# A change to a kernel

A Trainium2 kernel in raw Bass. Each change is traced through the code before it is run; then its result is given, and at the end why.

## The inputs

From the reference program:

~~~python
D_MODEL = 1024
BATCH = 1
SEQ = 256
DEPTH = 2
DEC_BATCH = 1
DEC_SEQ = 32
PAST_LEN = 128
CHUNK = 64
EPS = 1e-6
ROPE_THETA = 10000.0
NEG = -1e30
A_HEADS = 8
A_KV_HEADS = 2
A_GROUP = A_HEADS // A_KV_HEADS
A_HEAD_DIM = 64
WINDOW = 128
WIN_CHUNKS = WINDOW // CHUNK
A_SCALE = A_HEAD_DIM ** -0.5
B_HEADS = 8
B_NOPE = 64
B_ROPE = 32
B_V = 64
B_QK = B_NOPE + B_ROPE
Q_LORA = 256
KV_LORA = 128
B_SCALE = B_QK ** -0.5
Q_BLOCK = 128
MIX_WIDTH = A_HEADS * A_HEAD_DIM + B_HEADS * B_V
S0 = A_HEADS * A_HEAD_DIM
S1 = S0 + A_KV_HEADS * A_HEAD_DIM
S2 = S1 + A_KV_HEADS * A_HEAD_DIM
S3 = S2 + Q_LORA
S4 = S3 + KV_LORA
IN_WIDTH = S4 + B_ROPE
D_FF = 2816
N_EXPERTS = 8
TOP_K = 2
N_DENSE = (DEPTH + 1) // 2
N_MOE = DEPTH // 2
kernel_name = 'hybrid_swa_sink_mla_streaming_step'
~~~

The reference program's inputs, by name, type and shape:

~~~text
x_prompt: float32 [1, 256, 1024]
x_sample: float32 [1, 32, 1024]
cache_swa_k: float32 [2, 1, 128, 2, 64]
cache_swa_v: float32 [2, 1, 128, 2, 64]
cache_mla_ckv: float32 [2, 1, 128, 128]
cache_mla_krope: float32 [2, 1, 128, 32]
ln_attn: float32 [2, 1024]
w_in: float32 [2, 1024, 1184]
a_q_norm: float32 [2, 64]
a_k_norm: float32 [2, 64]
a_sinks: float32 [2, 8]
b_cq_norm: float32 [2, 256]
b_w_uq: float32 [2, 256, 768]
b_ckv_norm: float32 [2, 128]
b_w_ukv: float32 [2, 128, 1024]
b_qn_norm: float32 [2, 64]
b_qr_norm: float32 [2, 32]
b_kn_norm: float32 [2, 64]
b_kr_norm: float32 [2, 32]
w_o: float32 [2, 1024, 1024]
ln_ffn: float32 [2, 1024]
ffn_w_gate: float32 [1, 1024, 2816]
ffn_w_up: float32 [1, 1024, 2816]
ffn_w_down: float32 [1, 2816, 1024]
moe_router: float32 [1, 1024, 8]
moe_w_gate: float32 [1, 8, 1024, 2816]
moe_w_up: float32 [1, 8, 1024, 2816]
moe_w_down: float32 [1, 8, 2816, 1024]
~~~

## The kernel

This version passes the check below. Parts that the changes do not touch are left out, as marked.

~~~python
from contextlib import ExitStack
import concourse.bass as bass
from concourse import mybir
F32 = mybir.dt.float32
F32R = mybir.dt.float32r
I32 = mybir.dt.int32
U32 = mybir.dt.uint32
ALU = mybir.AluOpType
ACT = mybir.ActivationFunctionType
AX_X = mybir.AxisListType.X
P = 128
D = 1024
KD = D // P
SEQ, DEC = 256, 32
TOK = SEQ + DEC
ROWS = [P, P, DEC]
TOFF = [0, P, 2 * P]
CHUNK, WINDOW = 64, 128
HEADS, KVH, HD = 8, 2, 64
GRP = HEADS // KVH
NOPE, ROPE, VD, QK = 64, 32, 64, 96
QL, KL = 256, 128
S0, S1, S2 = HEADS * HD, HEADS * HD + KVH * HD, HEADS * HD + 2 * KVH * HD
S3, S4 = S2 + QL, S2 + QL + KL
IN_W = S4 + ROPE
DFF = 2816
FT = DFF // P
NE = 8
DEPTH = 2
EPS = 1e-6
A_SCALE, B_SCALE = HD ** -0.5, QK ** -0.5
KEYS = 4
KOFF = [0, 128, 256, 384]
NKEY = 416
KROWS = [P, P, P, DEC]
KT_OF_TILE = [0, 1, 3]
KEYS_OF = [(0, 1), (0, 2), (2, 4)]
SLOTS = P
ROUNDS = (TOK + SLOTS - 1) // SLOTS
NJ = NE * ROUNDS
CW = 512
CHUNKS = (DFF + CW - 1) // CW
WIDTH = [min(CW, DFF - CW * c) for c in range(CHUNKS)]
DW = 2 * P
DCH = DFF // DW
RING = 6
DENSE_PAIRS, MOE_PAIRS = 3, 4
SLOT_W = 2048
ABSENT = 1000.0
CONST = {}
# ... lines 51 to 56 left out
CONST_W = _at
GAIN = {}
# ... lines 59 to 63 left out
GAIN_W = _at
ITEMS = [("k", 2), ("k", 0), ("q", 0), ("k", 1), ("q", 1), ("q", 2), ("k", 3)]
GROUPS = [(typ, t, hg) for typ in "ab" for t in range(3) for hg in range(2)]
FRONT = [("za", 0), ("zc", 0), ("tc",), ("item", 0),
         ("za", 1), ("tq", 0), ("zc", 1), ("titem", 0), ("item", 1), ("item", 2),
         ("za", 2), ("tq", 1), ("titem", 1), ("zc", 2), ("titem", 2), ("item", 3), ("item", 4),
         ("tq", 2), ("titem", 3), ("titem", 4), ("item", 5), ("item", 6), ("titem", 5), ("titem", 6)]
STEPS = len(GROUPS) + 2
NEEDS = {g: [i for i, (kind, t) in enumerate(ITEMS) if (t == tile if kind == "q" else KEYS_OF[tile][0] <= t < KEYS_OF[tile][1])]
         for g, (typ, tile, _) in enumerate(GROUPS) if typ == "b"}
TO_STEP = [STEPS - 4, STEPS - 2, STEPS - 1]
DENSE = [(m, i) for i in range(DCH) for m in ("gate", "up")] + [("down", c, g) for c in range(2) for g in range(6)]
def weight_plan():
    plan = []
    for layer in range(DEPTH):
        plan += [("in", layer, c, h) for c in range(2) for h in range(2)] + [("in", layer, 2, 0)]
        plan += [("uq", layer)]
        plan += [None] * (-(len(plan) + 4) % RING)
        plan += [("wo", layer, c, h) for c in range(2) for h in range(2)]
        if layer == 0:
            plan += DENSE
            plan += [None] * (-len(plan) % RING)
    return plan
def expert_plan():
    order = []
    for c in range(CHUNKS + 2):
        if c < CHUNKS:
            order += [(m, c, h) for m in ("gate", "up") for h in range(2)]
        if c >= 2:
            order += [("down", c - 2, h) for h in range(2)]
    return order
def moe_events():
    at = {key: u for u, key in enumerate(expert_plan())}
    ev = {}
    def put(u, what, c=0):
        ev.setdefault(u, []).append((what, c))
    put(at["up", 0, 1] + MOE_PAIRS, "act", 0)
    put(at["up", 0, 1] + MOE_PAIRS + 1, "scatter")
    for c in range(1, CHUNKS):
        put(at["up", c, 1] + MOE_PAIRS, "act", c)
        if c == 1:
            put(at["up", 1, 1] + MOE_PAIRS, "slots")
        put((at["up", 1, 1] if c == 1 else at["down", c - 2, 1]) + MOE_PAIRS, "turned", c - 1)
    put(at["up", 2, 1] + MOE_PAIRS + 2, "picks")
    put(at["down", CHUNKS - 3, 1] + MOE_PAIRS + 1, "tokens")
    put(at["down", CHUNKS - 2, 1] + MOE_PAIRS, "turned", CHUNKS - 1)
    put(at["down", CHUNKS - 1, 1] + MOE_PAIRS, "output")
    return ev
def psum_plan():
    jobs = []
    for l in range(DEPTH):
        jobs += [("h", l, t) for t in range(3)]
        jobs += [(kind, l, *n) for kind, *n in FRONT]
        for g in range(STEPS):
            if g < len(GROUPS):
                jobs.append(("s", l, g))
            if 1 <= g <= len(GROUPS):
                jobs.append(("p", l, g - 1))
            if g >= 2:
                jobs.append(("o", l, g - 2))
            if g in TO_STEP:
                jobs.append(("to", l, TO_STEP.index(g)))
        for d in range(KD + 1):
            if d < KD:
                jobs.append(("wo", l, d))
            if d >= 1:
                jobs.append(("ty", l, d - 1))
        jobs += [("hf", l, t) for t in range(3)]
        if l == 0:
            jobs += [(m, i) for i in range(DCH) for m in ("gate", "up")]
            for c in range(2):
                jobs += [("dn", c, h) for h in range(2)]
                jobs += [("tz", d) for d in range(4 * c, 4 * c + 4)]
        else:
            jobs += [("router",), ("pos",)]
    return jobs
def build(nc, a, out, consts):
# ... lines 141 to 150 left out
    before = {}
# ... lines 152 to 158 left out
        if key is not None and key not in DENSE:
            tally[n % RING] += 1
            used_at[key] = tally[n % RING]
    EXPERT = expert_plan()
    unit = {key: u for u, key in enumerate(EXPERT)}
    MOE_EVENTS = moe_events()
# ... lines 165 to 167 left out
    with ExitStack() as ctx:
        def sb(name, shape, dt=F32):
            return ctx.enter_context(nc.sbuf_tensor(name, shape, dt))
        def sem(name):
            return ctx.enter_context(nc.semaphore(name))
# ... lines 173 to 176 left out
        ln_cols = sb("ln_cols", [P, 4 * KD])
        xres = sb("xres", [P, 3, D])
        ssx = sb("ssx", [P, 3])
        rtx = sb("rtx", [P, 3])
        rsx = sb("rsx", [P, 3])
        kc, vc, ckvc, krc = (sb("cache_" + n, [P, DEPTH, w]) for n, w in (("k", KVH * HD), ("v", KVH * HD), ("ckv", KL), ("kr", ROPE)))
        wr = sb("wr", [P, KD, NE])
# ... lines 184 to 192 left out
        def at(name, offset, shape, dt=F32):
            n = 1
            for s in shape[1:]:
                n *= s
            assert offset + n <= slab_w, (name, offset + n, slab_w)
            return nc.alloc_sbuf_tensor_at(name, shape, dt, offset=slab_at + 4 * offset)
        XN, HT = 0, 3 * D
        PHASE = HT + KD * TOK
# ... lines 201 to 205 left out
            def __init__(self, start):
                self.at = start
            def __call__(self, name, *shape, dt=F32):
                n = 1
                for s in shape:
                    n *= s
                start, self.at = self.at, self.at + (n + 7) // 8 * 8
                return at(name, start, [P, *shape], dt)
# ... lines 214 to 259 left out
        gate = carve("gate", 3, NJ + 1)
        posn = carve("posn", 3, NJ)
        possel = carve("possel", 3, NJ + 1)
# ... lines 263 to 266 left out
        pickT = carve("pickT", TOK, dt=F32R)
# ... lines 268 to 272 left out
        y_hi = carve("y_hi", D, dt=F32R)
        y_lo = carve("y_lo", D, dt=F32R)
        ps = ctx.enter_context(nc.psum_tensor("ps", [P, 8, 512], F32))
        loaded_x = sem("loaded_x")
        loaded_c = sem("loaded_c")
        loaded_ln = sem("loaded_ln")
        loaded_g = sem("loaded_g")
# ... lines 280 to 291 left out
        dve_step = sem("dve_step")
# ... lines 293 to 305 left out
        stored = sem("stored")
        hi_ready = sem("hi_ready")
        lo_ready = sem("lo_ready")
        pair_used = sem("pair_used")
# ... lines 310 to 318 left out
        gu_full = [sem("gu_full0"), sem("gu_full1")]
        silu_done = sem("silu_done")
        gu_free = [sem("gu_free0"), sem("gu_free1")]
# ... lines 322 to 328 left out
        y_free = sem("y_free")
        sc_full = sem("sc_full")
        sc_free = sem("sc_free")
        last_full = sem("last_full")
        moe_done = sem("moe_done")
        def C(name, rows=P):
            at, w = CONST[name]
            return cst[0:rows, at:at + w]
        def G(name, l, rows=P):
            at, w = GAIN[name]
            return gains[0:rows, l, at:at + w]
        def pair(key, rows=P):
            p = jobs[key] % 4
            return ps[0:rows, 2 * p:2 * p + 2, :].rearrange("p a b -> p (a b)")
        def slot(key, n, w):
            s = slot_of[key]
            return ring[:, s, 0:n * w].rearrange("p (n w) -> p n w", n=n)
        def wait_full(eng, key):
            eng.wait_ge(bank_full[jobs[key] % 4], jobs[key] // 4 + 1)
        def wait_out(eng, key):
            eng.wait_ge(bank_free[jobs[key] % 4], jobs[key] // 4 + 1)
        def wait_room(eng, key):
            if jobs[key] >= 4:
                eng.wait_ge(bank_free[jobs[key] % 4], jobs[key] // 4)
        def full(ins, key):
            ins.then_inc(bank_full[jobs[key] % 4], 1)
        def free(ins, key):
            ins.then_inc(bank_free[jobs[key] % 4], 1)
        def norm_no(l, w, t):
            return 3 * (2 * l + w) + t + 1
        def bc(v, n):
            return v.unsqueeze(2).to_broadcast([v.shape[0], v.shape[1], n])
        def bh(v, n):
            return v.unsqueeze(1).to_broadcast([v.shape[0], n, v.shape[1]])
        ND = len(DENSE)
# ... lines 364 to 369 left out
                unit_job[n] = ("dn", key[1], 1)
            else:
                down_used[n] = 5 * key[1] + key[2] + 1
        SC_BANKS = (0, 4, 2)
        DOWN_USED = 10
        def wait_pair(eng, n):
            m = n - DENSE_PAIRS
            if m >= 0:
                if m in unit_job:
                    wait_full(eng, unit_job[m])
                else:
                    eng.wait_ge(pair_used, down_used[m])
        def dense_size(key):
            return SLOT_W if key[0] != "down" or key[2] < 5 else SLOT_W // 2
        def moe_size(u):
            kind, c, h = EXPERT[u % len(EXPERT)]
            return 4 * WIDTH[c] if kind != "down" else WIDTH[c] // P // 2 * D
        GAINS_IN = 16 * len(GAIN) * DEPTH
        CACHES_IN = 16 * (1 + 4 * DEPTH)
# ... lines 389 to 412 left out
            def slot_room(key):
                if key in DENSE:
                    sp.wait_ge(lo_ready, DENSE.index(key) + 1)
                else:
                    sp.wait_ge(w_used[slot_of[key]], used_at[key])
# ... lines 418 to 428 left out
            def load_unit(u, e):
                kind, c, h = EXPERT[u]
                s = u % RING
                if kind != "down":
                    n, wd = 4, WIDTH[c]
                    src = a["moe_w_" + kind][0, bass.ds(e, 1)].rearrange("o (k p) n -> p (o k) n", p=P)[:, 4 * h:4 * h + 4, CW * c:CW * c + wd]
                else:
                    n, wd = WIDTH[c] // P // 2, D
                    k0 = 4 * c + n * h
                    src = a["moe_w_down"][0].rearrange("e (k p) n -> p (e k) n", p=P)[:, bass.ds(e * FT + k0, n), :]
                sp.dma_start(ring[:, s, 0:n * wd].rearrange("p (n w) -> p n w", n=n), src).then_inc(w_ready[s], 16)
# ... lines 440 to 442 left out
            def load_expert(j, e):
                after = sp.snap((e + 1) % NE)
                for u in range(RING, len(EXPERT) + RING):
                    sp.wait_ge(lo_ready, j * len(EXPERT) + (ND + u - RING + 1))
                    load_unit(u % len(EXPERT), e if u < len(EXPERT) else after)
# ... lines 448 to 456 left out
        def _(pool):
            pool.dma_start(wr[:, :, :], a["moe_router"][0].rearrange("(k p) e -> p k e", p=P)).then_inc(loaded_cache, 16)
            for l in range(DEPTH):
                pool.dma_start(kc[:, l, :], a["cache_swa_k"][l, 0].rearrange("s h d -> s (h d)")).then_inc(loaded_cache, 16)
                pool.dma_start(vc[:, l, :], a["cache_swa_v"][l, 0].rearrange("s h d -> s (h d)")).then_inc(loaded_cache, 16)
                pool.dma_start(ckvc[:, l, :], a["cache_mla_ckv"][l, 0]).then_inc(loaded_cache, 16)
                pool.dma_start(krc[:, l, :], a["cache_mla_krope"][l, 0]).then_inc(loaded_cache, 16)
            pool.wait_ge(loaded_g, GAINS_IN)
            pool.wait_ge(loaded_c, 16)
            for l in range(DEPTH):
                if l == 1:
                    wait_out(pool, ("to", 0, 2))
                for name, (rc, rsn, w) in rot.items():
                    cc = C("c64" if w == HD else "c32").rearrange("p (c w) -> p c w", c=2)
                    ss = C("s64" if w == HD else "s32").rearrange("p (c w) -> p c w", c=2)
                    g = G(name, l)
                    hw = w // 2
                    pool.tensor_tensor(rc[:, :, :], cc, bh(g, 2), ALU.mult)
                    pool.tensor_tensor(rsn[:, :, 0:hw], ss[:, :, 0:hw], bh(g[:, hw:w], 2), ALU.mult)
                    pool.tensor_tensor(rsn[:, :, hw:w], ss[:, :, hw:w], bh(g[:, 0:hw], 2), ALU.mult).then_inc(rot_ready, 1)
                pool.wait_ge(rows_ready, 3 * l + 3)
                for t in range(3):
                    rows = ROWS[t]
                    if t < 2:
                        o_c, o_r = out["ckv_p"][l, 0, t * P:(t + 1) * P, :], out["kr_p"][l, 0, t * P:(t + 1) * P, :]
                    else:
                        o_c, o_r = out["ckv_s"][l, 0], out["kr_s"][l, 0]
                    pool.dma_start(o_c, ckv[0:rows, t, :]).then_inc(stored, 16)
                    pool.dma_start(o_r, kr[0:rows, t, :]).then_inc(stored, 16)
                for t, o_k, o_v in ((1, out["k_p"], out["v_p"]), (2, out["k_s"], out["v_s"])):
                    rows = ROWS[t]
                    pool.dma_start(o_k[l, 0].rearrange("s h d -> s (h d)"), ka[0:rows, t, :]).then_inc(stored, 16)
                    pool.dma_start(o_v[l, 0].rearrange("s h d -> s (h d)"), v_sb[0:rows, t, :]).then_inc(stored, 16)
            pool.wait_ge(plan_ready, 1)
            rounds = pool.value_load(nround[0:1, 0:1], min_val=1, max_val=ROUNDS)
            surplus = [pool.snap(rounds * (NE * per_expert * 16) + 16 * (base_fills[s] + 1)) for s in range(MOE_PAIRS, RING)]
            pool.wait_ge(moe_done, 3)
            for t in range(2):
                pool.dma_start(out["y_p"][0, t * P:(t + 1) * P, :], xres[:, t, :]).then_inc(stored, 16)
            pool.dma_start(out["y_s"][0], xres[0:DEC, 2, :]).then_inc(stored, 16)
            pool.wait_ge(stored, 16 * (DEPTH * 10 + 3))
            for s, fills_ in zip(range(MOE_PAIRS, RING), surplus):
                pool.wait_ge(w_ready[s], fills_)
        @block.scalar
        def _(act):
            A = nc.scalar.activation
            act.dma_start(ln_rows[0:2 * KD, :], a["ln_attn"].rearrange("l (k p) -> (l k) p", p=P)).then_inc(loaded_ln, 16)
            act.dma_start(ln_rows[2 * KD:4 * KD, :], a["ln_ffn"].rearrange("l (k p) -> (l k) p", p=P)).then_inc(loaded_ln, 16)
            for l in range(DEPTH):
                for name, (at, w) in GAIN.items():
                    act.dma_start(gains[:, l, at:at + w], a[name][l:l + 1, :].to_broadcast([P, w])).then_inc(loaded_g, 16)
            def split_hi(src, n, hi, size):
                A(hi[:, 0:size], src[:, 0:size], ACT.Copy).then_inc(hi_ready, 1)
            def dense_hi_part(n):
                key = DENSE[n]
                act.wait_ge(w_ready[slot_of[key]], ready_at[key])
                wait_pair(act, n)
                split_hi(ring[:, slot_of[key], :], n, w_hi[n % DENSE_PAIRS], dense_size(key))
            def moe_hi_part(j, u, first=False):
                s = u % RING
                if first:
                    act.wait_ge(w_ready[s], 16 * (base_fills[s] + u // RING + 1))
                else:
                    act.wait_ge(w_ready[s], j * (16 * per_expert) + 16 * (base_fills[s] + u // RING + 1))
                    if u - MOE_PAIRS < len(EXPERT) - 1:
                        act.wait_ge(pair_used, j * (len(EXPERT) - 1) + (DOWN_USED + u - MOE_PAIRS + 1))
                    else:
                        act.wait_ge(y_full, j + 1)
                split_hi(ring[:, s, :], u, w_hi[u % MOE_PAIRS], moe_size(u))
            def norm(l, w):
                for t in range(3):
                    r = ROWS[t]
                    if w == 0 and l == 0:
                        act.wait_ge(loaded_x, 16 * 3)
                        act.wait_ge(loaded_c, 16)
                    elif w == 1:
                        wait_out(act, ("ty", l, KD - 1))
                    else:
                        wait_out(act, ("tz", KD - 1))
                    A(xn[0:r, t, :], xres[0:r, t, :], ACT.Square, accum_out=ssx[0:r, t:t + 1]).then_inc(sumsq_x, 1)
                for t in range(3):
                    r = ROWS[t]
                    act.wait_ge(sumsq_x, norm_no(l, w, t))
                    A(rtx[0:r, t:t + 1], ssx[0:r, t:t + 1], ACT.Sqrt, bias=C("eps", r), scale=1.0 / D).then_inc(root_x, 1)
            for l in range(DEPTH):
                norm(l, 0)
# ... lines 543 to 637 left out
                for d in range(KD):
# ... lines 639 to 641 left out
                    free(A(yT[:, 0, d % 2, :], pair(("wo", l, d))[:, 0:TOK], ACT.Copy), ("wo", l, d))
                    if d == 0:
                        act.wait_ge(stored, 16 * 10 * (l + 1))
                    if d >= 5 and l == 0:
                        dense_hi_part(d - 5)
                    elif d >= 5:
                        moe_hi_part(0, d - 5, first=True)
                norm(l, 1)
                if l == 1:
                    for u in range(3, MOE_PAIRS):
                        moe_hi_part(0, u, first=True)
                if l == 0:
                    wait_full(act, ("hf", 0, 2))
                    for t in range(3):
                        wait_out(act, ("hf", 0, t))
                        A(hT_hi[:, :, TOFF[t]:TOFF[t] + ROWS[t]], hT[:, :, TOFF[t]:TOFF[t] + ROWS[t]], ACT.Copy).then_inc(tok_hi, 1)
                    def activations(i):
                        b = i % 2
                        wait_full(act, ("gate", i))
                        if i >= 2:
                            wait_out(act, ("up", i - 2))
                        g = pair(("gate", i)).rearrange("p (f c) -> p f c", f=2)[:, :, 0:TOK]
                        free(A(sg[:, b, :, :], g, ACT.Silu), ("gate", i))
                    def act_high(i):
                        wait_out(act, ("up", i))
                        A(aT_hi[:, 2 * i:2 * i + 2, :], aa[:, i % 2, :, :], ACT.Copy).then_inc(dense_hi, 1)
                    def down_out(c):
                        for h in range(2):
                            wait_full(act, ("dn", c, h))
                            wait_full(act, ("tz", 2 * h + 1) if c else ("ty", 0, KD - 1))
                            v = pair(("dn", c, h)).rearrange("p (f c) -> p f c", f=2)[:, :, 0:TOK]
                            free(A(yT[:, h, :, :], v, ACT.Copy), ("dn", c, h))
# ... lines 674 to 692 left out
            def tokens_high(count):
                act.wait_ge(xg_rows, count)
                A(xg_hi[:, :, :], xg[:, :, :], ACT.Copy).then_inc(xg_high, 1)
            tokens_high(1)
            with act.Fori(0, rounds) as r_:
                with act.Fori(0, NE) as e:
                    j = act.snap(r_ * NE + e)
                    def silu(c):
                        q = c % 2
                        act.wait_ge(gu_full[q], j * 3 + (c // 2 + 1))
                        A(sgm[:, q, 0:WIDTH[c]], ps[:, 2 * (1 - q), 0:WIDTH[c]], ACT.Silu).then_inc(silu_done, 1)
                    def chunk_high(c):
                        b, w = c % 2, WIDTH[c] // P
                        act.wait_ge(aT_full, j * CHUNKS + (c + 1))
                        A(am_hi[:, b, 0:w, :], ps[:, 5 if b == 0 else 4, 0:w * P].rearrange("p (k c) -> p k c", k=w),
                          ACT.Copy).then_inc(aT_high, 1)
                    def output_high():
                        act.wait_ge(pickT_free, j + 1)
                        act.wait_ge(y_full, j + 1)
                        A(y_hi[:, :], ps[:, 6:8, :].rearrange("p a c -> p (a c)"), ACT.Copy, scale=gslot[:, 0:1]).then_inc(y_high, 1)
                    for u in range(MOE_PAIRS, len(EXPERT) + MOE_PAIRS):
                        for what, c in MOE_EVENTS.get(u, ()):
# ... lines 715 to 724 left out
        def _(dve):
            V = nc.vector
            steps = [0]
            def link(ins):
                steps[0] += 1
                ins.then_inc(dve_step, 1)
                dve.wait_ge(dve_step, steps[0])
            dve.wait_ge(ln_done, 1)
            V.tensor_copy(ln_cols[:, :], ps[:, 0, 0:4 * KD]).then_inc(ln_evac, 1)
            dve.wait_ge(ln_evac, 1)
            def split_lo(src, n_done, hi, lo, size):
                dve.wait_ge(hi_ready, n_done)
                V.tensor_tensor(lo[:, 0:size], src[:, 0:size], hi[:, 0:size].bitcast(F32), ALU.subtract).then_inc(lo_ready, 1)
            def dense_lo_part(n):
                key = DENSE[n]
                split_lo(ring[:, slot_of[key], :], n + 1, w_hi[n % DENSE_PAIRS], w_lo[n % DENSE_PAIRS], dense_size(key))
            def moe_lo_part(j, u, first=False):
                q = u % MOE_PAIRS
                done = ND + u + 1 if first else j * len(EXPERT) + (ND + u + 1)
                split_lo(ring[:, u % RING, :], done, w_hi[q], w_lo[q], moe_size(u))
            def norm(l, w):
                for t in range(3):
                    r = ROWS[t]
                    dve.wait_ge(root_x, norm_no(l, w, t))
                    link(V.reciprocal(rsx[0:r, t:t + 1], rtx[0:r, t:t + 1]))
                    V.tensor_scalar(xn[0:r, t, :], xres[0:r, t, :], rsx[0:r, t:t + 1], None, ALU.mult).then_inc(xn_ready, 1)
                for t in range(3):
                    r = ROWS[t]
                    key = ("hf" if w else "h", l, t)
                    wait_full(dve, key)
                    c0 = KD * (2 * w + l)
                    v = pair(key).rearrange("p (k c) -> p k c", k=KD)[:, :, 0:r]
                    free(V.tensor_tensor(hT[:, :, TOFF[t]:TOFF[t] + r], v, bc(ln_cols[:, c0:c0 + KD], r), ALU.mult), key)
# ... lines 758 to 774 left out
            for l in range(DEPTH):
# ... lines 776 to 832 left out
                            free(V.tensor_tensor(xr, x[:, :, NOPE:QK], bc(rs[0:r, 8:16], ROPE), ALU.mult), ("item", l, i))
# ... lines 834 to 838 left out
                            free(V.tensor_tensor(nope, x[:, :, 0:NOPE], bc(rs[0:r, 0:8], NOPE), ALU.mult), ("item", l, i))
# ... lines 840 to 890 left out
                def add_rows(key, d):
                    wait_full(dve, key)
                    v = pair(key).rearrange("p (t c) -> p t c", c=P)
                    V.tensor_tensor(xres[:, 0:2, d * P:(d + 1) * P], xres[:, 0:2, d * P:(d + 1) * P], v[:, 0:2, :], ALU.add)
                    free(V.tensor_tensor(xres[0:DEC, 2, d * P:(d + 1) * P], xres[0:DEC, 2, d * P:(d + 1) * P],
                                         v[0:DEC, 2, :], ALU.add), key)
                for d in range(KD):
                    add_rows(("ty", l, d), d)
                    if d >= 5 and l == 0:
                        dense_lo_part(d - 5)
                    elif d >= 5:
                        moe_lo_part(0, d - 5, first=True)
                norm(l, 1)
                if l == 1:
                    for u in range(3, MOE_PAIRS):
                        moe_lo_part(0, u, first=True)
                if l == 0:
                    for t in range(3):
                        c0, c1 = TOFF[t], TOFF[t] + ROWS[t]
# ... lines 910 to 912 left out
                    def activations(i):
                        b = i % 2
                        if i >= 2:
                            dve.wait_ge(dense_act, i - 1)
                        wait_out(dve, ("gate", i))
                        wait_full(dve, ("up", i))
                        u = pair(("up", i)).rearrange("p (f c) -> p f c", f=2)[:, :, 0:TOK]
                        free(V.tensor_tensor(aa[:, b, :, :], sg[:, b, :, :], u, ALU.mult), ("up", i))
                    def act_low(i):
                        dve.wait_ge(dense_hi, i + 1)
                        V.tensor_tensor(aT_lo[:, 2 * i:2 * i + 2, :], aa[:, i % 2, :, :], aT_hi[:, 2 * i:2 * i + 2, :].bitcast(F32),
                                        ALU.subtract).then_inc(dense_act, 1)
# ... lines 925 to 932 left out
                        dense_lo_part(n)
                    for d in range(4, KD):
                        add_rows(("tz", d), d)
            wait_full(dve, ("router",))
            dve.wait_ge(stored, 16 * 20)
            for t in range(3):
                r = ROWS[t]
                dve.wait_ge(tok_hi, 3 + t + 1)
                V.tensor_tensor(xn_lo[0:r, t, :], xn[0:r, t, :], xn_hi[0:r, t, :].bitcast(F32), ALU.subtract).then_inc(tok_ready, 1)
            V.memset(y_hi[:, :].bitcast(F32), 0.0)
            V.memset(y_lo[:, :].bitcast(F32), 0.0)
            V.memset(pickT[:, :].bitcast(F32), 0.0).then_inc(y_free, 1)
            V.memset(possel[:, :, NJ:NJ + 1], -ABSENT)
            link(V.memset(gate[:, :, NJ:NJ + 1], 0.0))
            lp = pair(("router",))
            iota8 = C("iota")[:, 0:NE]
            for t in range(3):
# ... lines 950 to 960 left out
            free(V.tensor_copy(cnt[0:1, 8:9], lp[0:1, 0:1]), ("router",))
# ... lines 962 to 988 left out
            def picks(col):
                for t in range(3):
                    r = ROWS[t]
                    V.tensor_copy(gcol[0:r, t:t + 1], gate[0:r, t, col])
                for t in range(3):
                    r = ROWS[t]
                    ins = V.tensor_scalar(pick[0:r, t, :], C("iota", r), possel[0:r, t, col], None, ALU.is_equal)
                ins.then_inc(pick_ready, 1)
            def tokens(count):
                dve.wait_ge(gathered, count)
                c0 = KD * 3
                V.tensor_tensor(xg[:, :, :], ps[:, 0:2, :].rearrange("p a (k c) -> p (a k) c", c=P),
                                bc(ln_cols[:, c0:c0 + KD], SLOTS), ALU.mult).then_inc(xg_rows, 1)
                dve.wait_ge(xg_high, count)
                V.tensor_tensor(xg_lo[:, :, :], xg[:, :, :], xg_hi[:, :, :].bitcast(F32), ALU.subtract).then_inc(xg_ready, 1)
            def add_tile(t, banks):
                r = ROWS[t]
                return V.tensor_tensor(xres[0:r, t, :], xres[0:r, t, :], ps[0:r, banks:banks + 2, :].rearrange("p a c -> p (a c)"), ALU.add)
            picks(slice(0, 1))
            tokens(1)
            with dve.Fori(0, rounds) as r_:
                with dve.Fori(0, NE) as e:
                    j = dve.snap(r_ * NE + e)
                    def activations(c):
                        q = c % 2
                        dve.wait_ge(silu_done, j * CHUNKS + (c + 1))
                        V.tensor_tensor(act_m[:, q, 0:WIDTH[c]], sgm[:, q, 0:WIDTH[c]], ps[:, 2 * (1 - q) + 1, 0:WIDTH[c]],
                                        ALU.mult).then_inc(gu_free[q], 1)
                    def chunk_low(c):
                        b, w = c % 2, WIDTH[c] // P
                        dve.wait_ge(aT_high, j * CHUNKS + (c + 1))
                        V.tensor_tensor(am_lo[:, b, 0:w, :], ps[:, 5 if b == 0 else 4, 0:w * P].rearrange("p (k c) -> p k c", k=w),
                                        am_hi[:, b, 0:w, :].bitcast(F32), ALU.subtract).then_inc(aT_free, 1)
                    def scatter():
                        for t in range(3):
                            dve.wait_ge(sc_full, j * 3 + (t + 1))
                            add_tile(t, SC_BANKS[t]).then_inc(sc_free, 1)
                    def slots():
                        dve.wait_ge(pickT_full, j + 1)
                        V.tensor_copy(gslot[:, :], ps[:, 4, TOK:TOK + 1])
                        V.tensor_copy(pickT[:, :], ps[:, 4, 0:TOK]).then_inc(pickT_free, 1)
                    def output_low():
                        dve.wait_ge(y_high, j + 1)
                        V.scalar_tensor_tensor(out=y_lo[:, :], in0=ps[:, 6:8, :].rearrange("p a c -> p (a c)"), scalar=gslot[:, 0:1],
                                               in1=y_hi[:, :].bitcast(F32), op0=ALU.mult, op1=ALU.subtract).then_inc(y_free, 1)
                    for u in range(MOE_PAIRS, len(EXPERT) + MOE_PAIRS):
                        for what, c in MOE_EVENTS.get(u, ()):
                            if what == "act":
                                activations(c)
                            elif what == "turned":
                                chunk_low(c)
                            elif what == "scatter":
                                scatter()
                            elif what == "slots":
                                slots()
                            elif what == "picks":
# ... lines 1045 to 1050 left out
            for t in range(3):
                dve.wait_ge(last_full, t + 1)
                add_tile(t, SC_BANKS[t]).then_inc(moe_done, 1)
        @block.tensor
        def _(pe):
# ... lines 1056 to 1058 left out
            def weights(key):
                if key not in seen:
                    seen.add(key)
                    pe.wait_ge(w_ready[slot_of[key]], ready_at[key])
            def used_up(ins, key):
                ins.then_inc(w_used[slot_of[key]], 1)
# ... lines 1065 to 1069 left out
            def turn(key, src, rows):
                wait_room(pe, key)
                v = pair(key)
                for k in range(KD):
                    ins = tr(v[:, k * P:k * P + rows], src[0:rows, k * P:(k + 1) * P], ident[0:rows, 0:rows])
                full(ins, key)
            def turn_back(key, src_T, src, last_of=None):
                wait_room(pe, key)
                wait_out(pe, src)
                v = pair(key)
                for t in range(3):
                    ins = tr(v[0:ROWS[t], t * P:(t + 1) * P], src_T[:, TOFF[t]:TOFF[t] + ROWS[t]], ident)
                    if t == 0 and last_of:
                        used_up(ins, last_of)
                full(ins, key)
# ... lines 1085 to 1318 left out
            PARTS = ((0, 0), (0, 1), (1, 0))
            def gather(count):
                pe.wait_ge(pick_ready, count)
                for k in range(KD):
                    for t in range(3):
                        for m, x in enumerate((xn_hi, xn_lo)):
                            ins = mm_(ps[:, k // 4, (k % 4) * P:(k % 4 + 1) * P], x[0:ROWS[t], t, k * P:(k + 1) * P],
                                      pick[0:ROWS[t], t, :], start=(t == 0 and m == 0), stop=(t == 2 and m == 1))
                ins.then_inc(gathered, 1)
            def scatter(done, before_last=None, first_inc=None):
                for t in range(3):
                    if t == 2 and before_last:
                        before_last()
                    for h in range(2):
                        for m, y in enumerate((y_hi, y_lo)):
                            ins = mm_(ps[0:ROWS[t], SC_BANKS[t] + h, :], pickT[:, TOFF[t]:TOFF[t] + ROWS[t]],
                                      y[:, 512 * h:512 * h + 512], start=(m == 0), stop=(m == 1))
                            if first_inc is not None and t == 0 and h == 0 and m == 0:
                                ins.then_inc(first_inc, 1)
                    ins.then_inc(done, 1)
            pe.wait_ge(tok_ready, 6)
            gather(1)
            with pe.Fori(0, rounds) as r_:
                with pe.Fori(0, NE) as e:
                    j = pe.snap(r_ * NE + e)
                    def wait_unit(u):
                        pe.wait_ge(lo_ready, j * len(EXPERT) + (ND + u + 1))
                    def gate_up(c):
                        q = c % 2
                        if c >= 2:
                            pe.wait_ge(gu_free[q], j * 3 + c // 2)
                        for m in range(2):
                            for k in range(KD):
                                u = unit[("gate", "up")[m], c, k // 4]
                                if k % 4 == 0:
                                    wait_unit(u)
                                w = [x[u % MOE_PAIRS][:, 0:4 * WIDTH[c]].rearrange("p (k c) -> p k c", k=4) for x in (w_hi, w_lo)]
                                for n, (wp, xp) in enumerate(PARTS):
                                    ins = mm_(ps[:, 2 * (1 - q) + m, 0:WIDTH[c]], (xg_hi, xg_lo)[xp][:, k, :], w[wp][:, k % 4, :],
                                              start=(k == 0 and n == 0), stop=(k == KD - 1 and n == 2))
                                if k % 4 == 3 and not (m == 1 and k == KD - 1):
                                    ins.then_inc(pair_used, 1)
                        ins.then_inc(gu_full[q], 1)
                    def turn_chunk(c):
                        b, w = c % 2, WIDTH[c] // P
                        pe.wait_ge(gu_free[b], j * 3 + (c // 2 + 1))
                        if c == 1:
                            pe.wait_ge(pickT_free, j + 1)
                        if c >= 2:
                            pe.wait_ge(aT_free, j * CHUNKS + (c - 1))
                        for k in range(w):
                            ins = tr(ps[:, 5 if b == 0 else 4, k * P:(k + 1) * P], act_m[:, b, k * P:(k + 1) * P], ident)
                        ins.then_inc(aT_full, 1)
                    def down(c):
                        b, n = c % 2, WIDTH[c] // P // 2
                        pe.wait_ge(aT_free, j * CHUNKS + (c + 1))
                        for k in range(2 * n):
                            u = unit["down", c, k // n]
                            if k % n == 0:
                                wait_unit(u)
                            w = [x[u % MOE_PAIRS][:, 0:n * D].rearrange("p (k c) -> p k c", k=n) for x in (w_hi, w_lo)]
                            first, last = (c == 0 and k == 0), (c == CHUNKS - 1 and k == 2 * n - 1)
                            for h in range(2):
                                for i, (wp, xp) in enumerate(PARTS):
                                    ins = mm_(ps[:, 6 + h, :], (am_hi, am_lo)[xp][:, b, k, :], w[wp][:, k % n, 512 * h:512 * h + 512],
                                              start=(first and i == 0), stop=(last and i == 2))
                                    if c + 2 < CHUNKS and k == 0 and h == 0 and i == 0:
                                        ins.then_inc(pair_used, 1)
                            if k % n == n - 1:
                                ins.then_inc(y_full if last else pair_used, 1)
                    pe.wait_ge(xg_ready, j + 1)
                    gate_up(0)
                    pe.wait_ge(y_free, j + 1)
                    scatter(sc_full, lambda: pe.wait_ge(gu_free[0], j * 3 + 1), pair_used)
                    pe.wait_ge(sc_free, j * 3 + 1)
                    gate_up(1)
                    pe.wait_ge(sc_free, j * 3 + 2)
                    for t in range(3):
                        ins = tr(ps[:, 4, TOFF[t]:TOFF[t] + ROWS[t]], pick[0:ROWS[t], t, :].bitcast(F32), ident[0:ROWS[t], 0:ROWS[t]])
                        if t == 0:
                            ins.then_inc(pair_used, 1)
                    for t in range(3):
                        ins = mm_(ps[:, 4, TOK:TOK + 1], pick[0:ROWS[t], t, :].bitcast(F32), gcol[0:ROWS[t], t:t + 1],
                                  start=(t == 0), stop=(t == 2))
                    ins.then_inc(pickT_full, 1)
                    turn_chunk(0)
                    pe.wait_ge(sc_free, j * 3 + 3)
                    for c in range(2, CHUNKS):
                        gate_up(c)
                        down(c - 2)
                        turn_chunk(c - 1)
                    pe.wait_ge(gu_free[1], j * 3 + 3)
                    gather(j + 2)
                    down(CHUNKS - 2)
                    turn_chunk(CHUNKS - 1)
                    down(CHUNKS - 1)
            pe.wait_ge(y_free, rounds * NE + 1)
            pe.wait_ge(xg_ready, rounds * NE + 1)
            scatter(last_full)
_INS = ["x_prompt", "x_sample", "cache_swa_k", "cache_swa_v", "cache_mla_ckv", "cache_mla_krope", "ln_attn", "w_in",
        "a_q_norm", "a_k_norm", "a_sinks", "b_cq_norm", "b_w_uq", "b_ckv_norm", "b_w_ukv", "b_qn_norm", "b_qr_norm",
        "b_kn_norm", "b_kr_norm", "w_o", "ln_ffn", "ffn_w_gate", "ffn_w_up", "ffn_w_down", "moe_router", "moe_w_gate",
        "moe_w_up", "moe_w_down"]
_OUTS = [("y_p", (1, SEQ, D)), ("y_s", (1, DEC, D)), ("k_p", (DEPTH, 1, WINDOW, KVH, HD)), ("v_p", (DEPTH, 1, WINDOW, KVH, HD)),
         ("ckv_p", (DEPTH, 1, SEQ, KL)), ("kr_p", (DEPTH, 1, SEQ, ROPE)), ("k_s", (DEPTH, 1, DEC, KVH, HD)),
         ("v_s", (DEPTH, 1, DEC, KVH, HD)), ("ckv_s", (DEPTH, 1, DEC, KL)), ("kr_s", (DEPTH, 1, DEC, ROPE))]
def shape_constants():
    import numpy as np
    out = np.zeros((P, CONST_W), np.float32)
    def put(name, v):
        at, w = CONST[name]
        out[:, at:at + w] = v
# ... lines 1431 to 1454 left out
def kernel(**inputs):
# ... lines 1456 to 1460 left out
    for name in _INS:
        v = _np.ascontiguousarray(inputs[name])
        arrays[f"in_{name}"] = v
        a[name] = nc.dram_tensor(f"in_{name}", v.shape, mybir.dt.from_np(v.dtype), kind="ExternalInput").ap()
    arrays["shape_consts"] = shape_constants()
    consts = nc.dram_tensor("shape_consts", (P, CONST_W), F32, kind="ExternalInput").ap()
    for name, shape in _OUTS:
        out[name] = nc.dram_tensor(f"out_{name}", shape, F32, kind="ExternalOutput").ap()
# ... lines 1469 to 1472 left out
~~~

## The check

Each version is built for the chip and then run in the instruction-level simulator with its race detector on. The run must end, and the outputs must be finite and agree with the reference within bounds. A version can fail by a data race, a semaphore race, a deadlock, NaN or inf, wrong values, a read of memory that it has not written, or a refusal by the build. The simulator fills memory that was never written with NaN and refuses most reads of bytes that still belong to an earlier tile.

## Change 1, to the kernel above

~~~diff
--- before.py
+++ after.py
@@ -67,7 +67,7 @@
 FRONT = [("za", 0), ("zc", 0), ("tc",), ("item", 0),
          ("za", 1), ("tq", 0), ("zc", 1), ("titem", 0), ("item", 1), ("item", 2),
          ("za", 2), ("tq", 1), ("titem", 1), ("zc", 2), ("titem", 2), ("item", 3), ("item", 4),
-         ("tq", 2), ("titem", 3), ("titem", 4), ("item", 5), ("item", 6), ("titem", 5), ("titem", 6)]
+         ("tq", 2), ("titem", 3), ("item", 5), ("item", 6), ("titem", 4), ("titem", 5), ("titem", 6)]
 STEPS = len(GROUPS) + 2
 NEEDS = {g: [i for i, (kind, t) in enumerate(ITEMS) if (t == tile if kind == "q" else KEYS_OF[tile][0] <= t < KEYS_OF[tile][1])]
          for g, (typ, tile, _) in enumerate(GROUPS) if typ == "b"}
@@ -98,7 +98,9 @@
     def put(u, what, c=0):
         ev.setdefault(u, []).append((what, c))
     put(at["up", 0, 1] + MOE_PAIRS, "act", 0)
-    put(at["up", 0, 1] + MOE_PAIRS + 1, "scatter")
+    put(at["up", 0, 0] + MOE_PAIRS, "scatter", 0)
+    put(at["up", 0, 0] + MOE_PAIRS, "scatter", 1)
+    put(at["up", 0, 1] + MOE_PAIRS + 1, "scatter", 2)
     for c in range(1, CHUNKS):
         put(at["up", c, 1] + MOE_PAIRS, "act", c)
         if c == 1:
@@ -106,7 +108,7 @@
         put((at["up", 1, 1] if c == 1 else at["down", c - 2, 1]) + MOE_PAIRS, "turned", c - 1)
     put(at["up", 2, 1] + MOE_PAIRS + 2, "picks")
     put(at["down", CHUNKS - 3, 1] + MOE_PAIRS + 1, "tokens")
-    put(at["down", CHUNKS - 2, 1] + MOE_PAIRS, "turned", CHUNKS - 1)
+    put(at["down", CHUNKS - 3, 1] + MOE_PAIRS + 1, "turned", CHUNKS - 1)
     put(at["down", CHUNKS - 1, 1] + MOE_PAIRS, "output")
     return ev
 def psum_plan():
@@ -177,6 +179,7 @@
         ln_cols = sb("ln_cols", [P, 4 * KD])
         xres = sb("xres", [P, 3, D])
         ssx = sb("ssx", [P, 3])
+        warm = sb("warm", [P, 1])
         rtx = sb("rtx", [P, 3])
         rsx = sb("rsx", [P, 3])
         kc, vc, ckvc, krc = (sb("cache_" + n, [P, DEPTH, w]) for n, w in (("k", KVH * HD), ("v", KVH * HD), ("ckv", KL), ("kr", ROPE)))
@@ -273,6 +276,7 @@
         y_hi = carve("y_hi", D, dt=F32R)
         y_lo = carve("y_lo", D, dt=F32R)
         ps = ctx.enter_context(nc.psum_tensor("ps", [P, 8, 512], F32))
+        warm_set = sem("warm_set")
         loaded_x = sem("loaded_x")
         loaded_c = sem("loaded_c")
         loaded_ln = sem("loaded_ln")
@@ -370,7 +374,8 @@
                 unit_job[n] = ("dn", key[1], 1)
             else:
                 down_used[n] = 5 * key[1] + key[2] + 1
-        SC_BANKS = (0, 4, 2)
+        SC_BANKS = (0, 4, 4)
+        SPLIT_AT = (2, 3, 5)
         DOWN_USED = 10
         def wait_pair(eng, n):
             m = n - DENSE_PAIRS
@@ -505,6 +510,7 @@
             for l in range(DEPTH):
                 for name, (at, w) in GAIN.items():
                     act.dma_start(gains[:, l, at:at + w], a[name][l:l + 1, :].to_broadcast([P, w])).then_inc(loaded_g, 16)
+            act.wait_ge(warm_set, 1)
             def split_hi(src, n, hi, size):
                 A(hi[:, 0:size], src[:, 0:size], ACT.Copy).then_inc(hi_ready, 1)
             def dense_hi_part(n):
@@ -524,6 +530,7 @@
                         act.wait_ge(y_full, j + 1)
                 split_hi(ring[:, s, :], u, w_hi[u % MOE_PAIRS], moe_size(u))
             def norm(l, w):
+                A(warm[:, 0:1], warm[:, 0:1], ACT.Sqrt)
                 for t in range(3):
                     r = ROWS[t]
                     if w == 0 and l == 0:
@@ -642,10 +649,10 @@
                     free(A(yT[:, 0, d % 2, :], pair(("wo", l, d))[:, 0:TOK], ACT.Copy), ("wo", l, d))
                     if d == 0:
                         act.wait_ge(stored, 16 * 10 * (l + 1))
-                    if d >= 5 and l == 0:
-                        dense_hi_part(d - 5)
-                    elif d >= 5:
-                        moe_hi_part(0, d - 5, first=True)
+                    if d in SPLIT_AT and l == 0:
+                        dense_hi_part(SPLIT_AT.index(d))
+                    elif d in SPLIT_AT:
+                        moe_hi_part(0, SPLIT_AT.index(d), first=True)
                 norm(l, 1)
                 if l == 1:
                     for u in range(3, MOE_PAIRS):
@@ -697,6 +704,7 @@
             with act.Fori(0, rounds) as r_:
                 with act.Fori(0, NE) as e:
                     j = act.snap(r_ * NE + e)
+                    A(warm[:, 0:1], warm[:, 0:1], ACT.Silu)
                     def silu(c):
                         q = c % 2
                         act.wait_ge(gu_full[q], j * 3 + (c // 2 + 1))
@@ -728,7 +736,8 @@
             def link(ins):
                 steps[0] += 1
                 ins.then_inc(dve_step, 1)
-                dve.wait_ge(dve_step, steps[0])
+                V.memset(warm[:, :], 0.0).then_inc(warm_set, 1)
+            dve.wait_ge(dve_step, steps[0])
             dve.wait_ge(ln_done, 1)
             V.tensor_copy(ln_cols[:, :], ps[:, 0, 0:4 * KD]).then_inc(ln_evac, 1)
             dve.wait_ge(ln_evac, 1)
@@ -896,14 +905,18 @@
                                          v[0:DEC, 2, :], ALU.add), key)
                 for d in range(KD):
                     add_rows(("ty", l, d), d)
-                    if d >= 5 and l == 0:
-                        dense_lo_part(d - 5)
-                    elif d >= 5:
-                        moe_lo_part(0, d - 5, first=True)
+                    if l == 1 and d == 4:
+                        dve.wait_ge(stored, 16 * 20)
+                        V.memset(y_hi[:, :].bitcast(F32), 0.0)
+                        V.memset(y_lo[:, :].bitcast(F32), 0.0)
+                        V.memset(pickT[:, :].bitcast(F32), 0.0).then_inc(y_free, 1)
+                        V.memset(possel[:, :, NJ:NJ + 1], -ABSENT)
+                        link(V.memset(gate[:, :, NJ:NJ + 1], 0.0))
+                    if d in SPLIT_AT and l == 0:
+                        dense_lo_part(SPLIT_AT.index(d))
+                    elif d in SPLIT_AT:
+                        moe_lo_part(0, SPLIT_AT.index(d), first=True)
                 norm(l, 1)
-                if l == 1:
-                    for u in range(3, MOE_PAIRS):
-                        moe_lo_part(0, u, first=True)
                 if l == 0:
                     for t in range(3):
                         c0, c1 = TOFF[t], TOFF[t] + ROWS[t]
@@ -933,17 +946,13 @@
                         dense_lo_part(n)
                     for d in range(4, KD):
                         add_rows(("tz", d), d)
-            wait_full(dve, ("router",))
-            dve.wait_ge(stored, 16 * 20)
             for t in range(3):
                 r = ROWS[t]
                 dve.wait_ge(tok_hi, 3 + t + 1)
                 V.tensor_tensor(xn_lo[0:r, t, :], xn[0:r, t, :], xn_hi[0:r, t, :].bitcast(F32), ALU.subtract).then_inc(tok_ready, 1)
-            V.memset(y_hi[:, :].bitcast(F32), 0.0)
-            V.memset(y_lo[:, :].bitcast(F32), 0.0)
-            V.memset(pickT[:, :].bitcast(F32), 0.0).then_inc(y_free, 1)
-            V.memset(possel[:, :, NJ:NJ + 1], -ABSENT)
-            link(V.memset(gate[:, :, NJ:NJ + 1], 0.0))
+            for u in range(3, MOE_PAIRS):
+                moe_lo_part(0, u, first=True)
+            wait_full(dve, ("router",))
             lp = pair(("router",))
             iota8 = C("iota")[:, 0:NE]
             for t in range(3):
@@ -1019,10 +1028,9 @@
                         dve.wait_ge(aT_high, j * CHUNKS + (c + 1))
                         V.tensor_tensor(am_lo[:, b, 0:w, :], ps[:, 5 if b == 0 else 4, 0:w * P].rearrange("p (k c) -> p k c", k=w),
                                         am_hi[:, b, 0:w, :].bitcast(F32), ALU.subtract).then_inc(aT_free, 1)
-                    def scatter():
-                        for t in range(3):
-                            dve.wait_ge(sc_full, j * 3 + (t + 1))
-                            add_tile(t, SC_BANKS[t]).then_inc(sc_free, 1)
+                    def scatter(t):
+                        dve.wait_ge(sc_full, j * 3 + (t + 1))
+                        add_tile(t, SC_BANKS[t]).then_inc(sc_free, 1)
                     def slots():
                         dve.wait_ge(pickT_full, j + 1)
                         V.tensor_copy(gslot[:, :], ps[:, 4, TOK:TOK + 1])
@@ -1038,7 +1046,7 @@
                             elif what == "turned":
                                 chunk_low(c)
                             elif what == "scatter":
-                                scatter()
+                                scatter(c)
                             elif what == "slots":
                                 slots()
                             elif what == "picks":
@@ -1325,17 +1333,14 @@
                             ins = mm_(ps[:, k // 4, (k % 4) * P:(k % 4 + 1) * P], x[0:ROWS[t], t, k * P:(k + 1) * P],
                                       pick[0:ROWS[t], t, :], start=(t == 0 and m == 0), stop=(t == 2 and m == 1))
                 ins.then_inc(gathered, 1)
-            def scatter(done, before_last=None, first_inc=None):
-                for t in range(3):
-                    if t == 2 and before_last:
-                        before_last()
-                    for h in range(2):
-                        for m, y in enumerate((y_hi, y_lo)):
-                            ins = mm_(ps[0:ROWS[t], SC_BANKS[t] + h, :], pickT[:, TOFF[t]:TOFF[t] + ROWS[t]],
-                                      y[:, 512 * h:512 * h + 512], start=(m == 0), stop=(m == 1))
-                            if first_inc is not None and t == 0 and h == 0 and m == 0:
-                                ins.then_inc(first_inc, 1)
-                    ins.then_inc(done, 1)
+            def scatter(t, done, first_inc=None):
+                for h in range(2):
+                    for m, y in enumerate((y_hi, y_lo)):
+                        ins = mm_(ps[0:ROWS[t], SC_BANKS[t] + h, :], pickT[:, TOFF[t]:TOFF[t] + ROWS[t]],
+                                  y[:, 512 * h:512 * h + 512], start=(m == 0), stop=(m == 1))
+                        if first_inc is not None and h == 0 and m == 0:
+                            ins.then_inc(first_inc, 1)
+                ins.then_inc(done, 1)
             pe.wait_ge(tok_ready, 6)
             gather(1)
             with pe.Fori(0, rounds) as r_:
@@ -1343,11 +1348,11 @@
                     j = pe.snap(r_ * NE + e)
                     def wait_unit(u):
                         pe.wait_ge(lo_ready, j * len(EXPERT) + (ND + u + 1))
-                    def gate_up(c):
+                    def gate_up(c, parts=(0, 1)):
                         q = c % 2
                         if c >= 2:
                             pe.wait_ge(gu_free[q], j * 3 + c // 2)
-                        for m in range(2):
+                        for m in parts:
                             for k in range(KD):
                                 u = unit[("gate", "up")[m], c, k // 4]
                                 if k % 4 == 0:
@@ -1358,7 +1363,8 @@
                                               start=(k == 0 and n == 0), stop=(k == KD - 1 and n == 2))
                                 if k % 4 == 3 and not (m == 1 and k == KD - 1):
                                     ins.then_inc(pair_used, 1)
-                        ins.then_inc(gu_full[q], 1)
+                        if 1 in parts:
+                            ins.then_inc(gu_full[q], 1)
                     def turn_chunk(c):
                         b, w = c % 2, WIDTH[c] // P
                         pe.wait_ge(gu_free[b], j * 3 + (c // 2 + 1))
@@ -1387,12 +1393,15 @@
                             if k % n == n - 1:
                                 ins.then_inc(y_full if last else pair_used, 1)
                     pe.wait_ge(xg_ready, j + 1)
-                    gate_up(0)
+                    gate_up(0, (0,))
                     pe.wait_ge(y_free, j + 1)
-                    scatter(sc_full, lambda: pe.wait_ge(gu_free[0], j * 3 + 1), pair_used)
-                    pe.wait_ge(sc_free, j * 3 + 1)
+                    scatter(0, sc_full)
+                    scatter(1, sc_full)
+                    gate_up(0, (1,))
+                    pe.wait_ge(sc_free, j * 3 + 2)
+                    scatter(2, sc_full, pair_used)
                     gate_up(1)
-                    pe.wait_ge(sc_free, j * 3 + 2)
+                    pe.wait_ge(sc_free, j * 3 + 3)
                     for t in range(3):
                         ins = tr(ps[:, 4, TOFF[t]:TOFF[t] + ROWS[t]], pick[0:ROWS[t], t, :].bitcast(F32), ident[0:ROWS[t], 0:ROWS[t]])
                         if t == 0:
@@ -1402,19 +1411,21 @@
                                   start=(t == 0), stop=(t == 2))
                     ins.then_inc(pickT_full, 1)
                     turn_chunk(0)
-                    pe.wait_ge(sc_free, j * 3 + 3)
                     for c in range(2, CHUNKS):
                         gate_up(c)
                         down(c - 2)
                         turn_chunk(c - 1)
                     pe.wait_ge(gu_free[1], j * 3 + 3)
                     gather(j + 2)
+                    turn_chunk(CHUNKS - 1)
                     down(CHUNKS - 2)
-                    turn_chunk(CHUNKS - 1)
                     down(CHUNKS - 1)
             pe.wait_ge(y_free, rounds * NE + 1)
             pe.wait_ge(xg_ready, rounds * NE + 1)
-            scatter(last_full)
+            for t in range(3):
+                if t == 2:
+                    pe.wait_ge(moe_done, 2)
+                scatter(t, last_full)
 _INS = ["x_prompt", "x_sample", "cache_swa_k", "cache_swa_v", "cache_mla_ckv", "cache_mla_krope", "ln_attn", "w_in",
         "a_q_norm", "a_k_norm", "a_sinks", "b_cq_norm", "b_w_uq", "b_ckv_norm", "b_w_ukv", "b_qn_norm", "b_qr_norm",
         "b_kn_norm", "b_kr_norm", "w_o", "ln_ffn", "ffn_w_gate", "ffn_w_up", "ffn_w_down", "moe_router", "moe_w_gate",
~~~

### Trace

1. The hunks, in order.
 - `FRONT`: `item 5` and `item 6` now precede `titem 4`, so PSUM job numbers move.
 - `moe_events`: scatter becomes three events, and `turned` for chunk 5 moves earlier.
 - New SBUF tile `warm` [128, 1] and new semaphore `warm_set`.
 - `SC_BANKS` becomes (0, 4, 4); `SPLIT_AT` is (2, 3, 5).
 - ACT: `act.wait_ge(warm_set, 1)` after the gain loads, a warm Sqrt at the head of `norm`, a warm Silu per expert, splits at d = 2, 3, 5.
 - DVE: the body of `link` changes; the wait on `dve_step` moves outside it.
 - DVE: clears of `y_hi`, `y_lo`, `pickT`, `possel` and `gate` move to l = 1, d = 4; the low split of unit 3 moves after `tok_ready`; `wait_full(router)` moves after both.
 - DVE and PE scatter become per tile, `gate_up` takes `parts`, the last turn precedes `down(4)`, and the final scatter waits on `moe_done`.

2. `FRONT`. The jobs `item 5`, `item 6` and `titem 4` take other numbers, hence other bank pairs by `jobs[key] % 4`. The consumers' order lies mostly in left-out lines 543-637 and 776-890, so this hunk cannot be settled from the printed code.

3. Expert loop, banks. CHUNKS is 6. `gate_up(0)` writes banks 2 and 3, scatter 0 writes 0 and 1, scatter 1 writes 4 and 5. Does anything still live in 4 or 5 when scatter 1 starts? Chunks 4 and 5 of the previous expert used banks 5 and 4; their DVE reads precede `output_low`, whose `y_free` reaches j + 1 before the scatter. Closed. Scatter 2 reuses 4 and 5 after `pe.wait_ge(sc_free, j * 3 + 2)`, which for j = 0 is 2: tiles 0 and 1 are both added. The pick transposes into bank 4 wait for 3, and `turn_chunk(0)` into bank 5 follows them.

4. `pair_used` counts for unit 3. Gate 0 gives two increments, up 0 gives one, and its last matmul gives `gu_full[0]` instead. The fourth is `first_inc` of scatter 2, issued after `gate_up(0, (1,))`; the skill page on TensorE states that matmuls complete in program order, so the fourth increment implies that unit 3 has been read. Total and order are unchanged.

5. DVE events. `up 0 0` is unit 2, so scatters 0 and 1 fall at u = 6, `act 0` at 7, scatter 2 at 8. PE issues scatters 0 and 1 after units 0 and 1 only, so no cycle appears there. For chunk 5, `turn_chunk(5)` waits `aT_free >= 6j + 4`, so bank 4 has been drained of chunk 3. `am_hi[:, 1]` was last read by `down(3)`, which PE issued earlier, and ACT's rewrite waits `aT_full`. Closed.

6. Final scatter: the wait `moe_done >= 2` needs the DVE adds of tiles 0 and 1, each after `last_full` 1 and 2. Both are issued before tile 2. Closed.

7. The new `link`:
 `ins.then_inc(dve_step, 1)`
 `V.memset(warm[:, :], 0.0).then_inc(warm_set, 1)`
 and, at the block's level, `dve.wait_ge(dve_step, steps[0])`.
 The block-level wait executes once with `steps[0]` = 0, so it waits for nothing. The memset belongs to the function body and is issued only when `link` is called. The only printed increment of `warm_set` is this one.

8. Who needs `warm_set`? ACT issues its `ln_rows` and `gains` loads, then `act.wait_ge(warm_set, 1)`. Everything ACT computes comes after: `norm(0, 0)` with Square, `sumsq_x`, Sqrt and `root_x`.

9. When does DVE first call `link`? Printed start: `dve.wait_ge(ln_done, 1)`, the copy to `ln_cols`, `dve.wait_ge(ln_evac, 1)`, then definitions. The first printed call is in DVE `norm`: `dve.wait_ge(root_x, norm_no(l, w, t))` followed by `link(V.reciprocal(...))`. For l = 0, w = 0, t = 0 the threshold is 3 * 0 + 0 + 1 = 1.
 `root_x` reaches 1 only by ACT's first Sqrt into `rtx`. That Sqrt is behind `warm_set >= 1`. `warm_set` reaches 1 only by the memset in `link`, which is behind `root_x >= 1`. The cycle is ACT to DVE to ACT.

10. Can anything break the cycle? `ln_done` concerns the transpose of `ln_rows`, whose loads ACT issues before its wait, so DVE passes that point and reaches `norm`. PE then has no `xn_ready` to use, and Pool stops at `rows_ready >= 3`. An escape would need a `link` call in left-out lines 758-774 or at the head of the layer loop before `norm(0, 0)`. Lines 758-774 are left out; no printed line shows such a call.

11. If an early call existed, what would follow? `rsx` is written by `reciprocal` and read as the pointer scalar of the next `tensor_scalar`, with no wait between. The skill page on VectorE reports exactly a [P, 1] result used as the next instruction's scalar as stale on trn2, DRAIN notwithstanding. That would be a data race. Further, every `link` rewrites `warm`, which ACT's warm Sqrt reads and writes; nothing printed orders the `link` memset at l = 1, d = 4 with the warm Sqrt of `norm(1, 1)`. Both lie beyond the point where DVE stops.

12. Moved clears at l = 1, d = 4. They wait `stored >= 320`, all twenty stores of both layers. `y_free` still gets its first increment before the loop. Whether the carved addresses of `y_hi`, `y_lo`, `pickT`, `possel` and `gate` overlap attention buffers still in use depends on left-out offsets. The `link` here, as elsewhere, no longer waits.

13. Unit 3's low split now follows the three `tok_ready` instructions, and ACT's high split of unit 3 follows `norm(1, 1)`. The placement of `tok_hi` in ACT is left out; it also lies beyond the first stop.

14. Weighing. The expert-loop rearrangement closes on its counts. The lost wait in `link` is a real unordered read of `rsx`, but the engine never gets to issue it, because the only printed signal for `warm_set` sits behind `root_x`, and `root_x` sits behind `warm_set`. On the printed lines that cycle holds on every schedule and comes first, near the very start. The forecast is a deadlock, with the race of step 11 as the alternative should a hidden early `link` call exist.

Verdict before the run: it deadlocks (chance of passing: 2 in 100).

### Result

The version deadlocked.

~~~text
DeadlockException: Deadlock detected!
simulate(): machine quiescent with 53 timeline(s) still parked — deadlock:
  core 0 I-139: parked on SemWait { wait: SyncWait { sync_type: semaphore, id: 115, ant_name: Some("w_used2"), wait_mode: sem_ge_imm, wait_value: Some(1), wait_reg: None }, receive_overhead_ns: 0 }
  core 0 I-1941: parked on SemWait { wait: SyncWait { sync_type: semaphore, id: 131, ant_name: Some("root_x"), wait_mode: sem_ge_imm, wait_value: Some(1), wait_reg: None }, receive_overhead_ns: 7 }
  core 0 I-3384: parked on SemWait { wait: SyncWait { sync_type: semaphore, id: 132, ant_name: Some("xn_ready"), wait_mode: sem_ge_imm, wait_value: Some(1), wait_reg: None }, receive_overhead_ns: 29 }
[cut]
~~~

## Trying a fix

Steps 7 to 9 found this fault. DVE's `root_x` wait for 1 and PE's `xn_ready` wait for 1 match that cycle; the cut message hides ACT. The `warm` memset must run once before any ACT-dependent wait, and `link` must regain its own wait.

~~~diff
--- before.py
+++ after.py
@@ -737,6 +737,6 @@
                 steps[0] += 1
                 ins.then_inc(dve_step, 1)
-                V.memset(warm[:, :], 0.0).then_inc(warm_set, 1)
-            dve.wait_ge(dve_step, steps[0])
+                dve.wait_ge(dve_step, steps[0])
+            V.memset(warm[:, :], 0.0).then_inc(warm_set, 1)
             dve.wait_ge(ln_done, 1)
             V.tensor_copy(ln_cols[:, :], ps[:, 0, 0:4 * KD]).then_inc(ln_evac, 1)
~~~

DVE now clears `warm` first, before any wait, so ACT passes `warm_set` and reaches the Sqrt that raises `root_x`. Each linked result is again waited for, which also removes the stale `rsx` read of step 11, and no later memset touches `warm`. The remaining risk is a fault that the early stop hid: the reordered `FRONT` or the moved clears, whose overlaps rest on left-out lines. The printed expert-loop counts close, so a pass is likely. Chance of passing: 88 in 100.

The patched version passed the check.

The pass confirms that the first stop is gone and that no fault which the check finds is left in the patched version. It does not show that the stop hid nothing, since the patch also gives `link` its wait back. The patched version was not run on a chip. The patch cures the fault: the one clear of `warm` precedes every DVE wait, and `link` waits again. Nothing that the change set out to do is given up. The reordered `FRONT` and the moved clears passed only together with the rest, so neither is proven alone.

## Why change 1 failed

The rule comes from the code: a signal issued only behind a wait that needs it never arrives. Before the change ACT had no `warm_set` wait at its start, and `link` held its own wait on `dve_step`, so `rsx` was complete before `tensor_scalar` read it. The semaphore cycle needs nothing peculiar to the simulator, so a chip would hang too (not run).

The trace in hindsight. The forecast was right. Step 11 is false in one detail: the new `link` issues `V.memset(warm[:, :], 0.0)` between `reciprocal` and `tensor_scalar`, so `rsx` is not used by the very next instruction. The Trainium skill's VectorE page reports stale values for consecutive instructions and says that one intervening DVE op removes them. The read still has no semaphore ordering it, so what the patch takes away there is an unordered read, not the stale read that the page measured. Step 9 decided the case. The message and the pass together settle step 10's doubt. DVE is parked on `root_x` for 1, and of the patch's two edits only the earlier `warm_set` increment can free a stopped engine, so no left-out `link` call came early enough to free ACT. Step 11's two later faults were never reached, and the patched version has neither. Steps 2, 12 and 13 left open the `FRONT` order, the carved addresses and the place of `tok_hi`, all on left-out lines. The pass of the patched version settles these for the checker only.

To carry over. When an edit adds a start-up signal next to a helper function, check whether the increment is issued at definition level or only when the helper is called, then follow the first call back through its waits to the waiter. Check also that the helper's own wait is still inside its body.
